# A change to a kernel

A Trainium2 kernel in raw Bass. Each change is traced through the code before it is run; then its result is given, and at the end why.

## The inputs

From the reference program:

~~~python
D_MODEL = 1024
BATCH = 1
SEQ = 512
DEPTH = 2
MEM_LEN = 256
ROPE_THETA = 10000.0
EPS = 1e-6
Q_BLOCK = 128
MAX_POS_OFFSET = 4096
DIFF_HEADS = 8
DIFF_HEAD_DIM = 64
DIFF_V_DIM = 2 * DIFF_HEAD_DIM
DIFF_QK_W = DIFF_HEADS * 2 * DIFF_HEAD_DIM
DIFF_V_W = DIFF_HEADS * DIFF_V_DIM
MLA_HEADS = 8
MLA_Q_LORA = 384
MLA_KV_LORA = 256
MLA_NOPE_DIM = 64
MLA_ROPE_DIM = 32
MLA_V_DIM = 64
MLA_QK_DIM = MLA_NOPE_DIM + MLA_ROPE_DIM
MLA_V_W = MLA_HEADS * MLA_V_DIM
CROSS_HEADS = 4
CROSS_HEAD_DIM = 128
CROSS_W = CROSS_HEADS * CROSS_HEAD_DIM
N_BRANCHES = 3
D_FF = 4 * D_MODEL
IN_SIZES = (DIFF_QK_W, DIFF_QK_W, DIFF_V_W, MLA_Q_LORA, MLA_KV_LORA + MLA_ROPE_DIM, CROSS_W, N_BRANCHES * D_MODEL)
IN_WIDTH = sum(IN_SIZES)
D_MIX = D_MODEL
W_GROUP = D_MIX // 4
HEAD_DIM = 64
ROT_DIM = HEAD_DIM // 4
ROPE_THETA_2 = 500000.0
DSA_HEADS = W_GROUP // HEAD_DIM
IDX_HEADS = 8
IDX_DIM = 32
IDX_ROT = IDX_DIM // 4
DSA_TOPK = 256
NSA_HEADS = W_GROUP // HEAD_DIM
CMP_LEN = 32
def setup_inputs(seed=0):
    out = dict(first_inputs(seed))
    for name, value in second_inputs(seed + 1).items():
        if name != "x":
            out[name + "_2"] = value
    return out
def setup_inputs(seed=0):
    import zlib
    import numpy as np
    out = dict(_drawn_inputs(seed))
    spreads = {}
    factors = {'g_mix': 4.753,
     'b_gate': 8.0,
     'diff_q_gain': 8.0,
     'diff_k_gain': 7.863,
     'diff_lambda': 3.702,
     'diff_out_gain': 7.744,
     'mla_qa_gain': 8.0,
     'mla_kva_gain': 8.0,
     'mla_q_gain': 8.0,
     'mla_k_gain': 8.0,
     'mem_gain': 8.0,
     'cross_q_gain': 8.0,
     'cross_k_gain': 8.0,
     'g_mlp': 2.876,
     'pe_cmp_2': 64.0,
     'norm_w_2': 4.89,
     'w_cmp_k_2': 8.0,
     'w_cmp_v_2': 3.893,
     'pool_scale_2': 8.0}
    for name, (base, spread) in spreads.items():
        noise = np.random.default_rng([zlib.crc32(name.encode()), seed]).standard_normal(out[name].shape)
        drawn = base * np.exp(spread * noise) if base else spread * noise
        out[name] = __import__('jax').numpy.asarray(drawn.astype(out[name].dtype))
    for name, factor in factors.items():
        out[name] = (out[name] * factor).astype(out[name].dtype)
    return out
~~~

## The kernel

This version passes the check below. Parts that the changes do not touch are left out, as marked.

~~~python
from contextlib import ExitStack
import math
import numpy as np
import concourse.bass as bass
from concourse import mybir
F32 = mybir.dt.float32
BF16 = mybir.dt.bfloat16
F32R = mybir.dt.float32r
I32 = mybir.dt.int32
ALU = mybir.AluOpType
ACT = mybir.ActivationFunctionType
AX = mybir.AxisListType
P = 128
SEQ, D, DEPTH, MEM = 512, 1024, 2, 256
TT = SEQ // P
KC = D // P
W512 = 512
EPS = 1e-6
NEG = -1e30
MARK = -3e38
DH, DHD = 8, 64
# ... lines 22 to 28 left out
NCMP, CLEN, CSTR = 31, 32, 16
# ... lines 30 to 42 left out
class Order:
    def __init__(self, groups):
        self.groups = groups
        self.names = list(groups)
        hosts = [n for n in self.names if "inside" not in groups[n] and "beside" not in groups[n]]
        self.half = {n: k % 2 for k, n in enumerate(hosts)}
        self.half |= {n: self.half[groups[n]["beside"]] for n in self.names if "beside" in groups[n]}
        self.half |= {n: 1 - self.half[groups[n]["inside"]] for n in self.names if n not in self.half}
    def index(self, name):
        return self.names.index(name)
    def emptied(self, name):
        upto = self.names[:self.index(name) + 1]
        return (sum(self.groups[n]["by"] == "act" for n in upto),
                sum(self.groups[n]["by"] == "dve" for n in upto))
def program(nc, io, out):
    ctx = ExitStack()
    with ctx:
        def sb(name, shape, dt=F32):
            return ctx.enter_context(nc.sbuf_tensor(name, shape, dt))
        def sem(name):
            return ctx.enter_context(nc.semaphore(name))
# ... lines 64 to 71 left out
            "parts": sb("weight_parts", [P, PARTS, 2, W512], F32R),
            "zero": sb("zero", [P, 1]),
            "warm": sb("warm", [P, 1]),
            "x_squares": sb("x_squares", [P, 3, TT]),
            "probs": sb("probs", [P, 3, 2, W512]),
            "probs_t": sb("probs_key_major", [P, 2, 2, W512]),
            "ident": sb("ident", [P, P]),
            "ident16": sb("ident16", [P, P], BF16),
            "causal16": sb("causal16", [P, P], BF16),
            "causal": sb("causal", [P, P]),
            "cmp16": sb("cmp_mask16", [P, TT, NCMP], BF16),
            "rope": sb("rope_tables", [P, TT, 96]),
            "small": sb("small", [P, 2128]),
# ... lines 85 to 88 left out
        assert m["arena_at"] % 32 == 0
        for name, where, at, chunks, width in (("memt", "outs_at", 4096, KC, MEM), ("ot", "arena_at", 0, 16, SEQ),
                                               ("ut", "arena_at", 0, 16, SEQ), ("latt", "outs_at", 0, 5, SEQ),
                                               ("mrg", "outs_at", 0, KC, SEQ)):
            m[name] = [nc.alloc_sbuf_tensor_at(f"{name}_{part}", [P, chunks, width], F32R,
# ... lines 94 to 103 stand in the diff
            signals[n]["slab_landed"] = [sem(f"slab_landed{i}_{n}") for i in range(SLOTS)]
        layer_sems = range(signals[0]["slab_high"].num, signals[-1]["slab_landed"][-1].num + 1)
        run_layers(nc, block_one, io, m, signals)
        nc.gpsimd.sem_clear(layer_sems)
        nc.all_engine_barrier()
        run_layers(nc, block_two, io, m, signals)
def run_layers(nc, make, io, m, signals):
# ... lines 111 to 113 left out
    with nc.Block() as block:
        @block.sync
        def _(sp):
            for part in layers:
                part.program["sync"](sp)
        @block.gpsimd
        def _(pool):
            for part in layers:
                part.program["gpsimd"](pool)
        @block.tensor
        def _(pe):
            for part in layers:
                part.program["tensor"](pe)
        @block.scalar
        def _(act):
            for part in layers:
                part.program["scalar"](act)
        @block.vector
# ... lines 132 to 208 stand in the diff
    "high_written",
    "banks_full",
    "act_emptied", "dve_emptied",
    "mean_squares", "roots",
    "small_loaded",
    "h_normed", "h_normed_act", "row_scaled", "row_squares", "x_added", "tile_full",
# ... lines 215 to 221 stand in the diff
TWO_SEMS = (
    "index_relu", "index_added", "a_ready", "b_ready", "blocks_ready", "cmp_ready", "chosen", "pooled",
    "w_small", "pool_mixed", "gated",
    "gain_landed", "left_gained", "rooted", "row_ready", "left_out", "right_out", "stored",
)
class Programs:
    def __init__(self, layer):
        self.layer, self.program = layer, {}
# ... lines 230 to 239 left out
class Layer:
    def __init__(self, nc, m, s, groups, layer, prev):
        self.nc, self.m, self.s, self.groups, self.layer, self.prev = nc, m, s, groups, layer, prev
        self.order = Order(groups)
        self.slabs = slabs_of(groups)
        self.slab_at = {key: n for n, key in enumerate(self.slabs)}
        self.last = [None, None]
        self.highs = 0
        self.high_by_act = ()
        self.first_wait = {}
    def banks(self, name):
        k = self.order.half[name]
        return self.m["ps"][:, 4 * k + (2 if "beside" in self.groups[name] else 0):4 * k + 4, :]
    def last_before(self, n, of):
        return max(k for k in range(len(self.prev.slabs)) if k % of == n % of)
# ... lines 255 to 262 stand in the diff
                sp.wait_ge(self.prev.s["slab_split"], self.last_before(n, SLOTS) + 1)
            c0, width = g["cols"]
            r0, per = g.get("row0", 0) + k * P, per_slab(g)
            src = g["w"][self.layer:self.layer + 1, r0:r0 + per * P, c0:c0 + width]
            sp.dma_start(self.m["ring"][:, n % SLOTS, 0:per * width].rearrange("p (k n) -> p k n", k=per),
                         src.rearrange("a (k p) n -> p (a k) n", p=P)).then_inc(self.s["slab_landed"][n % SLOTS], 16)
# ... lines 269 to 285 left out
    def split_slabs(self, pool, between=None):
        for n, (name, k) in enumerate(self.slabs):
            if between and (name, k) in between:
                between[name, k]()
            raw, high, low = self.parts_of(n)
            if n not in self.high_by_act:
                self.wait_slab(pool, n)
                self.nc.gpsimd.tensor_tensor(high, raw, self.m["zero"][:].broadcast_to([P, raw.shape[1]]),
                                             ALU.add).then_inc(self.s["slab_high"], 1)
            pool.wait_ge(self.s["slab_high"], n + 1)
            self.nc.gpsimd.tensor_tensor(low, raw, high.bitcast(F32), ALU.subtract).then_inc(self.s["slab_split"], 1)
    def write_slab_highs(self, act, numbers):
        for n in numbers:
            raw, high, _ = self.parts_of(n)
            self.wait_slab(act, n)
            act.wait_ge(self.s["slab_high"], n)
# ... lines 302 to 308 stand in the diff
    def begin(self, pe, name):
        half = self.order.half[name]
        if "beside" not in self.groups[name]:
            if self.last[half]:
# ... lines 313 to 315 left out
        self.last[half] = name
        if half in self.first_wait:
            pe.wait_ge(*self.first_wait.pop(half))
    def attend(self, pe, A, lo, hi, before_turns=None, projection=None, finished=None, every=1):
# ... lines 320 to 329 left out
        parts = [(0, A.scores), (3, A.turn), (4, A.weight)]
# ... lines 331 to 341 left out
    def project(self, pe, name, act, before=None):
        self.begin(pe, name)
        g, banks, parts = self.groups[name], self.banks(name), self.m["parts"]
        width, chunks, at = g["cols"][1], g["chunks"], g.get("at", 0)
        per = per_slab(g)
        for k in range(0, chunks, per):
            n = self.slab_at[name, k]
            if before and k in before:
                before[k]()
            tiles = g.get("tiles", TT) if g["major"] == "token" else width // P
            if "by_tile" in g and k + per == chunks:
                self.last_slab_by_tile(pe, g, n, k, banks, act).then_inc(self.s["banks_full"], 1)
                break
            for i, (a, b) in enumerate(((0, 0), (1, 0), (0, 1))):
                if i != 1:
                    pe.wait_ge(self.s["slab_split" if b else "slab_high"], n + 1)
                for j in range(per):
                    w, h = parts[:, n % PARTS, b, j * width:(j + 1) * width], act[a][:, at + k + j, :]
                    ends = dict(start=k + j == 0 and i == 0, stop=k + j == chunks - 1 and i == 2)
                    for t in range(tiles):
                        cut = slice(t * P, (t + 1) * P)
                        if g["major"] == "token":
                            last = self.nc.tensor.matmul(banks[:, t, 0:width], h[:, cut], w, **ends)
                        else:
                            last = self.nc.tensor.matmul(banks[:, t, :], w[:, cut], h, **ends)
            last.then_inc(self.s["banks_full" if k + per == chunks else "parts_free"], 1)
# ... lines 368 to 376 left out
    def turn(self, pe, name, tiles, per_bank=W512):
        self.begin(pe, name)
        banks = self.banks(name)
        for bank, col, src in tiles:
            width = src.shape[1]
            dst = banks[0:width, bank, col:col + P]
            if width > P // 2:
                last = self.nc.tensor.transpose(dst, src, self.m["ident"][:])
            else:
                last = self.nc.tensor.matmul(dst, src, self.m["ident"][:], start=True, stop=True)
# ... lines 387 to 405 left out
    def add_left(self, dve, name, junk, scale=None):
        v, x, sq = self.nc.vector, self.m["x"], self.m["x_squares"]
# ... lines 408 to 411 left out
            v.tensor_tensor(x[:, :, 0:W512], self.banks(name), x[:, :, 0:W512], ALU.add).then_inc(self.s["dve_emptied"], 1)
# ... lines 413 to 416 left out
    def add_right(self, dve, name, times, scale=None):
# ... lines 418 to 432 left out
        x, sq = self.m["x"], self.m["x_squares"]
# ... lines 434 to 438 left out
        v, sq = self.nc.vector, self.m["x_squares"]
# ... lines 440 to 456 left out
    def norm_last(self, act, stat, rows, dst):
        act.wait_ge(self.s["row_scaled"], 1)
        t = TT - 1
        self.nc.scalar.activation(dst[:, t, :], rows[:, t, :], ACT.Copy, scale=stat[:, t:t + 1]).then_inc(self.s["h_normed_act"], 1)
# ... lines 461 to 464 left out
    def full(self, eng, name):
        eng.wait_ge(self.s["banks_full"], self.order.index(name) + 1)
    def write_high(self, name, pieces):
        self.full(self.nc.scalar, name)
        for high, low, src, gain in pieces:
            self.nc.scalar.activation(high, src, ACT.Copy, scale=gain).then_inc(self.s["high_written"], 1)
    def write_low(self, name, pieces, per_bank=1):
        for i, (high, low, src, gain) in enumerate(pieces):
            if i % per_bank == 0:
                self.highs += per_bank
                self.nc.vector.wait_ge(self.s["high_written"], self.highs)
            last = self.nc.vector.scalar_tensor_tensor(low, src, gain, high.bitcast(F32), ALU.mult, ALU.subtract)
        last.then_inc(self.s["dve_emptied"], 1)
class Attention:
    def __init__(self, nc, m, s, units):
        self.nc, self.m, self.s, self.units = nc, m, s, units
    def round(self, i, lo, hi, parts, ahead=0):
# ... lines 482 to 491 left out
        return self.m["probs"][:, u % 3, :, 0:32 * a["tiles"]].rearrange("p j (t n) -> p j t n", n=32)[:, :, :, 0:a["width"]]
    def scores_by_tile(self, u):
        pe, a, last = self.nc.tensor, self.units[u], None
# ... lines 495 to 497 left out
        for t in range(a["tiles"]):
# ... lines 499 to 506 left out
        src = self.m["ps"][:, 2 * (u % 2):2 * (u % 2) + 2, 0:32 * a["tiles"]].rearrange("p j (t n) -> p j t n", n=32)[:, :, :, 0:a["width"]]
        out = a["stats"][:, 0]
        v.tensor_reduce(out, src, AX.X, ALU.max, negate=True)
# ... lines 510 to 512 left out
        v.tensor_tensor(self.by_tile(u), src, bc(out, [P, 2, a["tiles"], a["width"]], 3), ALU.add).then_inc(self.s["maxed"], 1)
# ... lines 514 to 525 left out
        v.tensor_tensor(p_, p_, bc(r, [P, 2, a["tiles"], a["width"]], 3), ALU.mult).then_inc(self.s["scaled"], 1)
    def turn_by_tile(self, u):
        pe, a, last = self.nc.tensor, self.units[u], None
# ... lines 529 to 533 left out
            for t in range(a["tiles"]):
# ... lines 535 to 537 left out
        pe, a, last = self.nc.tensor, self.units[u], None
# ... lines 539 to 549 left out
        if "tiles" in a:
# ... lines 551 to 563 left out
        if "tiles" in a:
# ... lines 565 to 591 left out
        if "tiles" in a:
# ... lines 593 to 595 left out
        blocks, rows = max(1, a["n"] // P), min(P, a["n"])
# ... lines 597 to 628 left out
        if "tiles" in a:
# ... lines 630 to 652 left out
        if "tiles" in a:
# ... lines 654 to 657 left out
        last = dve.tensor_reduce(out, self.m["ps"][:, 2 * (u % 2):2 * (u % 2) + 2, 0:a["n"]],
                                 AX.X, ALU.max, negate=True)
        last.then_inc(self.s["maxed"], 1)
    def exp(self, u):
# ... lines 662 to 665 left out
        if "tiles" in a:
            act.activation(self.by_tile(u), self.by_tile(u), ACT.Exp).then_inc(self.s["exped"], 1)
            return
        for j in range(2):
            last = act.activation(self.m["probs"][:, u % 3, j, 0:a["n"]],
                                  self.m["ps"][:, 2 * (u % 2) + j, 0:a["n"]], ACT.Exp,
                                  bias=self.m["negmax"][:, u % 4, j:j + 1],
                                  accum_out=self.m["rowsum"][:, u % 8, j:j + 1])
        last.then_inc(self.s["exped"], 1)
    def copy(self, u):
# ... lines 676 to 679 left out
        rows, width = min(P, a["n"]), max(P, a["n"])
        if "tiles" in a:
            rows, width = a["width"], P * a["tiles"]
        if "joined" in a:
            act.activation(self.m["probs_t"][:, u % 2, 0, 0:width], self.m["ps"][:, 4 + u % 2, 0:width],
                           ACT.Copy).then_inc(self.s["turned_copied"], 1)
            return
        act.activation(self.m["probs_t"][0:rows, u % 2, :, 0:width], self.m["ps"][0:rows, 4:6, 0:width],
                       ACT.Copy).then_inc(self.s["turned_copied"], 1)
def view(buf, at, *shape):
    size = int(np.prod(shape))
    names = "abcd"[:len(shape)]
    flat = buf[:, at:at + size]
    if len(shape) == 1:
        return flat
    return flat.rearrange(f"p ({' '.join(names)}) -> p {' '.join(names)}",
                          **{n: x for n, x in zip(names[1:], shape[1:])})
class Columns:
    def __init__(self, buf):
        self.buf, self.at = buf, 0
    def take(self, *shape):
        got = view(self.buf, self.at, *shape)
        self.at += int(np.prod(shape))
        assert self.at <= self.buf.shape[1], self.at
        return got
# ... lines 705 to 708 left out
def block_one(nc, io, m, s, layer, prev):
    tok = lambda w, c0, width, chunks=KC, by="act", **kw: dict(w=w, cols=(c0, width), chunks=chunks, major="token", by=by, **kw)
    feat = lambda w, c0, chunks=KC, by="act", **kw: dict(w=w, cols=(c0, W512), chunks=chunks, major="feature", by=by, **kw)
    turned, parts = dict(by="act"), dict(by="dve")
# ... lines 713 to 720 stand in the diff
        "dq1": tok(w_in, W512, W512, by="dve"), "dk0": tok(w_in, 2 * W512, W512, by="dve"), "dk1": tok(w_in, 3 * W512, W512),
        "lat0": tok(w_in, C_LAT, LATW // 2),
        "d_t0": dict(turned, inside="lat1"), "d_t1": dict(turned, inside="lat1"), "d_t2": dict(turned, inside="lat1"),
        "d_t3": dict(turned, inside="lat1"), "lat1": tok(w_in, C_LAT + LATW // 2, LATW // 2),
# ... lines 725 to 746 left out
    for f in range(2):
# ... lines 748 to 751 left out
        for half in range(2):
            groups[f"down{f}{half}"] = tok(io["w_mlp2"], half * W512, W512, FF // P // 2, by="dve", row0=f * FF // 2,
                                         **(dict(by_tile=True) if f and half else {}))
    L = Layer(nc, m, s, groups, layer, prev)
    full = L.full
    mk0, mv0 = L.slab_at["mk", 0], L.slab_at["mv", 0]
# ... lines 758 to 763 stand in the diff
    dv = view(arena, 16384, TT, D)
    memx = view(m["probs"][:].rearrange("p a b n -> p (a b n)"), 0, 2, D)
    memt, latt, ot, mrg, ut = m["memt"], m["latt"], m["ot"], m["mrg"], m["ut"]
    xq = view(arena, 12288, TT, W512)
    mk = view(arena, 14336, 2, W512)
    hn = view(arena, 16384, TT, D)
    xqt = view(arena, 16384, CH, SEQ)
    mkt = view(arena, 18432, CH, MEM)
    mv = view(arena, 19456, 2, W512)
# ... lines 773 to 784 left out
    sq = view(outs, 0, 4 * W512)
# ... lines 786 to 794 left out
    scratch = tabs.rearrange("p k t g d -> p (k t g d)")
    st_mem, st_h, st_d, st_lat, st_o = c.take(2), c.take(TT), c.take(TT, 32), c.take(TT, 2), c.take(TT, DH)
# ... lines 797 to 824 left out
    A = Attention(nc, m, s, units)
# ... lines 826 to 828 left out
    small = [
# ... lines 830 to 845 left out
    n_small, n_first = 16 * len(small), 1 if layer else 2
    def four(name, dst, at, gains, width=SEQ):
        return [(dst[0][:, at + c, :], dst[1][:, at + c, :], L.banks(name)[:, c, 0:width], gains(at + c)) for c in range(4)]
    col = lambda buf: (lambda k: buf[:, k:k + 1])
    split = {name: [(memt[0][:, c, :], memt[1][:, c, :], L.banks(name)[:, c // 2, (c % 2) * MEM:(c % 2 + 1) * MEM],
# ... lines 851 to 857 left out
    block = Programs(L)
    if True:
        @block.sync
        def _(sp):
# ... lines 862 to 868 stand in the diff
                pool.wait_ge(s["mla_scales"], 1)
                for src, st in ((qm, st_qm), (km, st_km)):
# ... lines 871 to 883 stand in the diff
                pe.wait_ge(s["h_normed_act"], 1)
                L.turn(pe, f"h_t{k}", [(c, t * P, hn[:, t, (4 * k + c) * P:(4 * k + c + 1) * P]) for c in range(4) for t in range(TT)])
            if layer:
# ... lines 887 to 895 stand in the diff
                pe.wait_ge(s["cross_normed"], 1)
                L.turn(pe, "xq_t", [(h, t * P, xq[:, t, h * P:(h + 1) * P]) for h in range(CH) for t in range(TT)])
            def turn_mk():
                L.turn(pe, "mk_t", [(h, t * P, mk[:, t, h * P:(h + 1) * P]) for h in range(CH) for t in range(2)])
# ... lines 900 to 936 left out
            L.project(pe, "wo0", mrg, {4 * k: lambda k=k: pe.wait_ge(s["merged"], k + 1) for k in range(2)})
# ... lines 938 to 942 left out
            def turn_left():
                L.emptied(pe, "wo0")
                turn_x(L.banks("wo0"), 0).then_inc(s["left_turned"], 1)
# ... lines 946 to 949 left out
            for f in range(2):
                for j in range(ups):
                    if f == j == 0:
                        L.project(pe, "up00", ht, {0: lambda: pe.wait_ge(s["left_split"], 1), 2: turn_right,
# ... lines 954 to 961 left out
        def _(act):
            a = nc.scalar
            emptied, root = s["act_emptied"], [0]
            def load_small(which):
                with nc.allow_non_contiguous_dma("vectors of a layer, four bytes each"):
                    for dst, src in which:
                        act.dma_start(dst, src).then_inc(s["small_loaded"], 16)
            load_small(small[:n_first])
            def roots(buf):
                root[0] += 1
                act.wait_ge(s["mean_squares"], root[0])
                a.activation(buf, buf, ACT.Sqrt).then_inc(s["roots"], 1)
            squares = [0]
            def square(name, tiles=TT):
                if squares[0]:
                    act.wait_ge(s["squares_used"], squares[0])
                squares[0] += 1
                a.activation(sq[:, 0:tiles * W512].rearrange("p (t n) -> p t n", t=tiles), L.banks(name)[:, 0:tiles, :],
                             ACT.Square).then_inc(s["squares"], 1)
            def empty(name, dst, tiles=4, width=W512):
                full(act, name)
                a.activation(dst, L.banks(name)[:, 0:tiles, 0:width], ACT.Copy).then_inc(emptied, 1)
            def scaled(name, pieces):
                full(act, name)
# ... lines 986 to 995 stand in the diff
            def high_of(name, pieces):
                full(act, name)
                for k in pieces:
# ... lines 999 to 1017 stand in the diff
            empty("xq", xq)
            roots(st_cross)
            act.wait_ge(s["lam_dots"], 1)
            a.activation(dots, dots, ACT.Exp).then_inc(s["lam_exps"], 1)
            act.wait_ge(s["small_loaded"], n_small)
            def after(g, name, following):
                first = L.slab_at[following, 0] if following else 0
                highs = (lambda a, b: L.write_slab_highs(act, range(first + a, first + b))) if following in led else lambda a, b: None
# ... lines 1026 to 1039 left out
            def square_last():
                act.wait_ge(s["squares_used"], squares[0])
                squares[0] += 1
                a.activation(sq[:, 0:TT * W512].rearrange("p (t n) -> p t n", t=TT), qk[:, :, 3 * W512:],
                             ACT.Square).then_inc(s["squares"], 1)
# ... lines 1045 to 1056 left out
            a.activation(latkv, L.banks("lat1")[:, :, rest:LATW // 2], ACT.Copy).then_inc(emptied, 1)
# ... lines 1058 to 1078 left out
            def round_out(u):
                act.wait_ge(s["weighted"], u + 1)
                h, i = units[u]["pair"], units[u]["i"]
                a.activation(od[:, i, h * P:(h + 1) * P], ps[:, 6 + u % 2, 0:P], ACT.Copy,
                             scale=m["recip"][:, u % 8, 0:1]).then_inc(s["finished"], 1)
# ... lines 1084 to 1112 left out
            for high, low, src, gain in left:
                a.activation(high, src, ACT.Copy, scale=gain).then_inc(s["high_written"], 1)
            L.square_right(act, 1, hn)
            L.write_high("h2_t1", split["h2_t1"])
            for f in range(2):
                if layer == 0 and f == 1:
                    roots(st_mem)
                    act.wait_ge(s["next_gain_loaded"], 16)
                    L.write_high("next_mem_t", split["next_mem_t"])
                for j in range(ups):
                    k = f * ups + j
                    if layer == k == 0:
                        with nc.allow_non_contiguous_dma("gains of the next layer, four bytes each"):
                            act.dma_start(*mem_gain(1)).then_inc(s["next_gain_loaded"], 16)
                    full(act, f"up{f}{j}")
                    if k >= 2:
                        act.wait_ge(s["dve_emptied"], L.order.emptied(f"up{(k - 2) // ups}{(k - 2) % ups}")[1])
# ... lines 1130 to 1134 left out
                    a.activation(ut[0][:, 4 * j:4 * j + 4, :], r, ACT.Copy).then_inc(s["high_written"], 1)
            L.square_right(act, 2, hn)
        @block.vector
        def _(dve):
            v = nc.vector
            norm, used = [0], [0]
            def rstd(buf, sizes):
# ... lines 1142 to 1146 left out
                dve.wait_ge(s["roots"], norm[0])
# ... lines 1148 to 1151 left out
            def head_sums(dst, tiles, heads, width):
                used[0] += 1
                dve.wait_ge(s["squares"], used[0])
                v.tensor_reduce(dst, sq[:, 0:tiles * heads * width].rearrange("p (t h d) -> p t h d", t=tiles, h=heads),
                                AX.X, ALU.add).then_inc(s["squares_used"], 1)
            def scale_mem():
                dve.wait_ge(s["roots"], norm[0])
                v.reciprocal(st_mem, st_mem)
                v.drain()
                for t in range(2):
                    last = v.tensor_scalar(memx[:, t, :], memx[:, t, :], st_mem[:, t:t + 1], None, ALU.mult)
                last.then_inc(s["mem_normed"], 1)
            def mean_mem(src):
# ... lines 1165 to 1181 stand in the diff
            v.drain()
            v.tensor_reduce(dots, lamw, AX.X, ALU.add).then_inc(s["lam_dots"], 1)
            v.tensor_scalar(qkg[:, 0, :], qkg[:, 0, :], DHD ** -0.5, None, ALU.mult)
            v.drain()
# ... lines 1186 to 1199 left out
            dve.wait_ge(s["lam_exps"], 1)
# ... lines 1201 to 1205 left out
            def rope_diff(g, source):
                stat = st_d[:, :, 8 * g:8 * (g + 1)]
                turns = [view(outs, 2048 + 1024 * k, TT, 8, 32) for k in range(2)]
                dst = qk[:, :, W512 * g:W512 * (g + 1)].rearrange("p t (h d) -> p t h d", h=8)
# ... lines 1210 to 1213 left out
                def products():
                    head_sums(stat, TT, 8, DHD)
                    v.drain()
                    v.tensor_scalar(stat, stat, 1.0 / DHD, EPS, ALU.mult, ALU.add).then_inc(s["mean_squares"], 1)
# ... lines 1218 to 1225 left out
                    if g < 3:
                        last.then_inc(s["dve_emptied"], 1)
                    dve.wait_ge(s["roots"], norm[0])
# ... lines 1229 to 1353 left out
                    v.tensor_tensor(merging if b == 0 else gated, L.banks(name), g, ALU.mult).then_inc(s["dve_emptied"], 1)
# ... lines 1355 to 1400 left out
def block_two(nc, io, m, s, layer, prev):
    w_in, x, ht, arena, outs, ps, ident = io["w_in_2"], m["x"], m["ht"], m["arena"], m["outs"], m["ps"], m["ident"]
    tok = lambda w, c0, width, by="act": dict(w=w, cols=(c0, width), chunks=KC, major="token", by=by)
# ... lines 1404 to 1406 left out
    groups = {
        "h_t0": by_dve, "h_t1": by_dve,
        "za0": tok(w_in, 0, A_W // 2), "za1": tok(w_in, A_W // 2, A_W // 2),
        "zb0": tok(w_in, Z_B, B_W // 2),
        "a_t0": dict(turned, inside="zb1"), "a_t1": dict(turned, inside="zb1"), "zb1": tok(w_in, Z_B + B_W // 2, B_W // 2),
        "ix10": dict(turned, inside="ag"), "ix11": dict(turned, inside="ag"), "ag": feat(Z_AGATE, 256),
# ... lines 1413 to 1419 left out
    L = Layer(nc, m, s, groups, layer, prev)
    full = L.full
# ... lines 1422 to 1437 left out
    hn = view(outs, 0, TT, D)
# ... lines 1439 to 1448 left out
    st_h, sg, top8 = c.take(TT), c.take(TT, 12), c.take(8)
    units = []
    rows = (slice(0, 64), slice(64, 128))
    for p2 in range(2):
        gates = sg[:, :, 6 * p2:6 * p2 + 6].rearrange("p i (j k) -> p k j i", j=2)
        shared = dict(pair=p2, bank=6 + p2, room=0, chunk=2 + p2)
        units.append(dict(shared, kind=0, i=0, n=TT * NCMP, tiles=TT, width=NCMP, mask=(m["cmp16"], 0), last=False,
                          q=[qbt[r, p2, :] for r in rows], k=[kcmpt[r, :] for r in rows], v=[vcmp[0:NCMP, 0:HD2]] * 2,
                          gate=gates[:, 0], stats=tile_stats[:, p2]))
        for i in (3, 0, 2, 1):
            n = (i + 1) * P
            q = [qbt[r, p2, i * P:(i + 1) * P] for r in rows]
            causal = (m["causal16"][:], i * P)
# ... lines 1462 to 1474 left out
    A = Attention(nc, m, s, units)
# ... lines 1476 to 1478 left out
    small = [(norm_w, one("norm_w_2").rearrange("a (c p) -> p (a c)", p=P))]
# ... lines 1480 to 1489 left out
    split = [[(ht[0][:, 4 * k + j, :], ht[1][:, 4 * k + j, :], L.banks(f"h_t{k}")[:, j, :], norm_w[:, 4 * k + j:4 * k + j + 1])
              for j in range(4)] for k in range(2)]
    final = layer == DEPTH - 1
    gain, left_mean = view(dup.rearrange("p k t n -> p (k t n)"), 0, D), top8[:, 0:TT]
    y, x_gained = view(arena, TT * D, TT, D), view(arena, 2 * TT * D, TT, W512)
    block = Programs(L)
    if True:
        @block.sync
        def _(sp):
# ... lines 1499 to 1505 stand in the diff
                    sp.wait_ge(s["right_out"], t + 1)
                    sp.dma_start(io["out"][0, t * P:(t + 1) * P, :], y[:, t, :]).then_inc(s["stored"], 16)
                sp.wait_ge(s["stored"], 16 * TT)
        @block.gpsimd
        def _(pool):
# ... lines 1511 to 1553 left out
        def _(pe):
# ... lines 1555 to 1619 left out
            def empty(name, pieces):
                full(act, name)
                for dst, src, func, scale in pieces:
                    last = a.activation(dst, src, func, scale=scale)
                last.then_inc(done, 1)
# ... lines 1625 to 1740 left out
                v.tensor_tensor(work[:, n - P:n], score[:, n - P:n], m["causal"][:], ALU.add)
                v.drain()
                def take():
                    v.max(top8, work[:, 0:n])
                    v.drain()
                    v.match_replace(work[:, 0:n], top8, work[:, 0:n], MARK)
                    v.drain()
# ... lines 1748 to 1802 left out
            v.tensor_scalar(left_mean, m["x_squares"][:, 0, :], 1.0 / D, EPS, ALU.mult, ALU.add)
# ... lines 1804 to 1821 left out
    causal = np.where(np.arange(P)[None, :] <= q[:, None], 0.0, NEG).astype(f)
# ... lines 1823 to 1829 left out
        ang = pos.astype(f)[:, None] * inv[None, :]
        return np.concatenate([np.cos(ang), np.sin(ang)], axis=1).astype(f)
# ... lines 1832 to 1850 left out
    arrays, io = {}, {}
# ... lines 1852 to 1854 left out
        io[name] = nc.dram_tensor(f"in_{name}", a.shape, mybir.dt.from_np(a.dtype), kind="ExternalInput").ap()
# ... lines 1856 to 1859 left out
~~~

## The check

Each version is built for the chip and then run in the instruction-level simulator with its race detector on. The run must end, and the outputs must be finite and agree with the reference within bounds. A version can fail by a data race, a semaphore race, a deadlock, NaN or inf, wrong values, a read of memory that it has not written, or a refusal by the build. The simulator fills memory that was never written with NaN and refuses most reads of bytes that still belong to an earlier tile.

## Change 1, to the kernel above

~~~diff
--- before.py
+++ after.py
@@ -94,10 +94,8 @@
                                                offset=m[where] + 4 * (at + k * chunks * width))
                        for k, part in enumerate(("high", "low"))]
         m["ps"] = ctx.enter_context(nc.psum_tensor("ps", [P, 8, W512], F32))
-        loaded, x_landed, angles, sines = (sem(n) for n in ("inputs_loaded", "x_landed", "angles_ready", "sines_ready"))
         io["out"] = out
-        mem_landed, mem_squared = sem("mem_landed"), sem("mem_squared")
-        prologue(nc, io, m, loaded, x_landed, angles, sines, mem_landed, mem_squared)
+        m["opening"] = Opening(nc, io, m, sem)
         signals = []
         for n in range(DEPTH):
             signals.append({name: sem(f"{name}_{n}") for name in SHARED_SEMS + ONE_SEMS + TWO_SEMS})
@@ -132,77 +130,85 @@
         def _(dve):
             for part in layers:
                 part.program["vector"](dve)
-def prologue(nc, io, m, loaded, x_landed, angles, sines, mem_landed, mem_squared):
-    small, rope = m["small"], m["rope"]
-    pos_i = small[:, 0:TT].bitcast(I32)
-    pos_f = small[:, TT:2 * TT]
-    freq = small[:, 16:64]
-    ang = small[:, 64:256].rearrange("p (t f) -> p t f", t=TT)
-    turns = small[:, 256:448].rearrange("p (t f) -> p t f", t=TT)
-    red = small[:, 448:832].rearrange("p (t f) -> p t f", t=TT)
-    masks = small[:, 832:832 + P + TT * NCMP]
-    C1 = 6.28125
-    C2 = float(np.float32(2 * math.pi - C1))
-    C3 = float(np.float32(2 * math.pi - C1 - C2))
-    MAGIC = 1.5 * 2 ** 23
-    PI = float(np.nextafter(np.float32(math.pi), np.float32(0)))
-    with nc.Block() as block:
-        @block.sync
-        def _(sp):
-            sp.dma_start(m["ident"][:], io["c_ident"]).then_inc(loaded, 16)
-            sp.dma_start(masks, io["c_masks"]).then_inc(loaded, 16)
-            sp.dma_start(freq, io["c_freq"].partition_broadcast(P)).then_inc(loaded, 16)
-            with nc.allow_non_contiguous_dma("positions, four bytes each"):
-                sp.dma_start(pos_i, io["positions"].rearrange("a (t p) -> p (a t)", p=P)).then_inc(loaded, 16)
-            sp.dma_start(view(m["probs"][:].rearrange("p a b n -> p (a b n)"), 0, 2, D),
-                         io["mem"].rearrange("a (t p) d -> p (a t) d", p=P)).then_inc(mem_landed, 16)
-            for t in range(2, TT):
-                sp.dma_start(m["x"][:, t, :], io["x"][0, t * P:(t + 1) * P, :]).then_inc(x_landed, 16)
-        @block.vector
-        def _(dve):
-            v = nc.vector
-            dve.wait_ge(loaded, 4 * 16)
-            v.memset(m["zero"][:], 0.0)
-            v.tensor_copy(m["ident16"][:], m["ident"][:])
-            v.tensor_copy(m["causal"][:], masks[:, 0:P])
-            v.tensor_copy(m["causal16"][:], masks[:, 0:P])
-            v.tensor_copy(m["cmp16"][:], masks[:, P:].rearrange("p (t n) -> p t n", t=TT))
-            v.tensor_copy(pos_f, pos_i)
+class Opening:
+    def __init__(self, nc, io, m, sem):
+        self.nc, self.io, self.m = nc, io, m
+        self.ident_landed, self.mem_landed, self.consts_landed = (sem(n) for n in ("ident_landed", "mem_landed", "consts_landed"))
+        self.x_landed = [sem(f"x_landed{t}") for t in range(TT)]
+        self.mem_split, self.angles, self.sines = sem("mem_split"), sem("angles_ready"), sem("sines_ready")
+        scratch = Columns(view(m["arena"], 4096, 2048))
+        self.pos_i = scratch.take(TT).bitcast(I32)
+        self.pos_f = scratch.take(TT)
+        self.freq = scratch.take(48)
+        self.ang, self.turns = scratch.take(TT, 48), scratch.take(TT, 48)
+        self.red = scratch.take(TT, 96)
+        self.masks = scratch.take(P + TT * NCMP)
+        self.mem = view(m["probs"][:].rearrange("p a b n -> p (a b n)"), 0, 2, D)
+    def load_first(self, sp):
+        sp.dma_start(self.m["ident"][:], self.io["c_ident"]).then_inc(self.ident_landed, 16)
+        for t in range(2):
+            sp.dma_start(self.mem[:, t, :], self.io["mem"][0, t * P:(t + 1) * P, :]).then_inc(self.mem_landed, 16)
+    def load_rest(self, sp):
+        for t in range(TT):
+            sp.dma_start(self.m["x"][:, t, :], self.io["x"][0, t * P:(t + 1) * P, :]).then_inc(self.x_landed[t], 16)
+        sp.dma_start(self.masks, self.io["c_masks"]).then_inc(self.consts_landed, 16)
+        sp.dma_start(self.freq, self.io["c_freq"].partition_broadcast(P)).then_inc(self.consts_landed, 16)
+        with self.nc.allow_non_contiguous_dma("positions, four bytes each"):
+            sp.dma_start(self.pos_i, self.io["positions"].rearrange("a (t p) -> p (a t)", p=P)).then_inc(self.consts_landed, 16)
+    def square_x(self, dve):
+        v, m = self.nc.vector, self.m
+        v.memset(m["x_squares"][:, 1, :], 0.0)
+        for t in range(TT):
+            dve.wait_ge(self.x_landed[t], 16)
+            rows = m["x"][:, t, :]
+            v.scalar_tensor_tensor(view(m["arena"], t * D, D), rows, 1.0, rows, ALU.mult, ALU.mult,
+                                   accum_out=m["x_squares"][:, 0, t:t + 1])
+        v.drain()
+    def square_mem(self, act):
+        for t in range(2):
+            act.wait_ge(self.mem_landed, 32)
+            last = self.nc.scalar.activation(view(self.m["arena"], 8192 + t * D, D), self.mem[:, t, :], ACT.Square,
+                                             accum_out=self.m["x_squares"][:, 2, t:t + 1])
+        return last
+    def reduce_angles(self, dve):
+        v, m = self.nc.vector, self.m
+        ang, turns, red = self.ang, self.turns, self.red
+        C1 = 6.28125
+        C2 = float(np.float32(2 * math.pi - C1))
+        C3 = float(np.float32(2 * math.pi - C1 - C2))
+        MAGIC = 1.5 * 2 ** 23
+        PI = float(np.nextafter(np.float32(math.pi), np.float32(0)))
+        dve.wait_ge(self.ident_landed, 16)
+        dve.wait_ge(self.consts_landed, 3 * 16)
+        v.tensor_copy(m["ident16"][:], m["ident"][:])
+        v.tensor_copy(m["causal"][:], self.masks[:, 0:P])
+        v.tensor_copy(m["causal16"][:], self.masks[:, 0:P])
+        v.tensor_copy(m["cmp16"][:], self.masks[:, P:].rearrange("p (t n) -> p t n", t=TT))
+        v.tensor_copy(self.pos_f, self.pos_i)
+        v.drain()
+        v.tensor_tensor(ang, self.pos_f.unsqueeze(2).broadcast_to([P, TT, 48]),
+                        self.freq.unsqueeze(1).broadcast_to([P, TT, 48]), ALU.mult)
+        v.drain()
+        for k, shift in ((0, 0.25), (1, 0.0)):
+            r = red[:, :, 48 * k:48 * (k + 1)]
+            v.tensor_scalar(turns, ang, 1 / (2 * math.pi), shift, ALU.mult, ALU.add)
             v.drain()
-            v.tensor_tensor(ang, pos_f.unsqueeze(2).broadcast_to([P, TT, 48]),
-                            freq.unsqueeze(1).broadcast_to([P, TT, 48]), ALU.mult)
+            v.tensor_scalar(turns, turns, MAGIC, None, ALU.add)
             v.drain()
-            for k, shift in ((0, 0.25), (1, 0.0)):
-                r = red[:, :, 48 * k:48 * (k + 1)]
-                v.tensor_scalar(turns, ang, 1 / (2 * math.pi), shift, ALU.mult, ALU.add)
-                v.drain()
-                v.tensor_scalar(turns, turns, MAGIC, None, ALU.add)
-                v.drain()
-                v.tensor_scalar(turns, turns, MAGIC, None, ALU.subtract)
-                v.drain()
-                for i, c in enumerate((C1, C2, C3)):
-                    v.scalar_tensor_tensor(r, turns, -c, ang if i == 0 else r, ALU.mult, ALU.add)
-                    v.drain()
-                if k == 0:
-                    v.tensor_scalar(r, r, math.pi / 2, None, ALU.add)
-                    v.drain()
-                v.tensor_scalar(r, r, PI, -PI, ALU.min, ALU.max)
-                v.drain()
-            v.memset(m["x_squares"][:, 1, :], 0.0).then_inc(angles, 1)
-        @block.scalar
-        def _(act):
-            for t in range(2):
-                act.dma_start(m["x"][:, t, :], io["x"][0, t * P:(t + 1) * P, :]).then_inc(x_landed, 16)
-            act.wait_ge(mem_landed, 16)
-            for t in range(2):
-                nc.scalar.activation(view(m["arena"], 8192 + t * D, D), view(m["probs"][:].rearrange("p a b n -> p (a b n)"), t * D, D),
-                                     ACT.Square, accum_out=m["x_squares"][:, 2, t:t + 1])
-            act.wait_ge(x_landed, 16 * TT)
-            for t in range(TT):
-                nc.scalar.activation(view(m["arena"], t * D, D), m["x"][:, t, :], ACT.Square, accum_out=m["x_squares"][:, 0, t:t + 1])
-            act.wait_ge(angles, 1)
-            nc.scalar.activation(rope[:], red, ACT.Sin)
-            nc.scalar.drain().then_inc(sines, 1)
+            v.tensor_scalar(turns, turns, MAGIC, None, ALU.subtract)
+            v.drain()
+            for i, c in enumerate((C1, C2, C3)):
+                v.scalar_tensor_tensor(r, turns, -c, ang if i == 0 else r, ALU.mult, ALU.add)
+                v.drain()
+            if k == 0:
+                v.tensor_scalar(r, r, math.pi / 2, None, ALU.add)
+                v.drain()
+            last = v.tensor_scalar(r, r, PI, -PI, ALU.min, ALU.max)
+            v.drain()
+        last.then_inc(self.angles, 1)
+    def make_sines(self, act):
+        act.wait_ge(self.angles, 1)
+        self.nc.scalar.activation(self.m["rope"][:], self.red, ACT.Sin).then_inc(self.sines, 1)
 SHARED_SEMS = (
     "slab_high", "slab_split",
     "parts_free",
@@ -215,7 +221,7 @@
     "scores", "maxed", "exped", "scaled", "turned", "turned_copied", "weighted", "finished",
 )
 ONE_SEMS = (
-    "squares", "squares_used", "next_mem_loaded", "next_gain_loaded", "lam_dots", "lam_exps",
+    "mem_squared", "squares", "squares_used", "next_mem_loaded", "next_gain_loaded", "lam_dots", "lam_exps",
     "mem_normed", "cross_normed", "latent_normed", "diff_roped", "mla_roped", "mla_scales",
     "outs_ready", "merging_done", "merged_high", "merged", "left_turned", "left_split",
 )
@@ -255,8 +261,8 @@
     def load_slabs(self, sp, between=None):
         for n, (name, k) in enumerate(self.slabs):
             g = self.groups[name]
-            if between and k == 0 and name in between:
-                between[name]()
+            if between and (name, k) in between:
+                between[name, k]()
             if n >= SLOTS:
                 sp.wait_ge(self.s["slab_split"], n - SLOTS + 1)
             elif self.prev:
@@ -302,7 +308,7 @@
             self.nc.scalar.activation(high, raw, ACT.Copy).then_inc(self.s["slab_high"], 1)
     def emptied(self, eng, name):
         a, d = self.order.emptied(name)
-        if a:
+        if a and not self.groups[name].get("alone"):
             eng.wait_ge(self.s["act_emptied"], a)
         if d:
             eng.wait_ge(self.s["dve_emptied"], d)
@@ -713,8 +719,9 @@
     w_in = io["w_in"]
     groups = {
         **({} if layer else {"mem_t": dict(parts, inside="mk")}),
-        "h_t0": dict(parts, inside="mk"), "mk": tok(io["w_mem_kv"], 0, W512, tiles=2),
-        "h_t1": dict(parts, inside="mv"),
+        **({"h_t0": dict(parts, inside="mk")} if layer else {}),
+        "mk": tok(io["w_mem_kv"], 0, W512, tiles=2),
+        **({} if layer else {"h_t0": dict(parts, inside="mv", alone=True)}), "h_t1": dict(parts, inside="mv", alone=not layer),
         "mv": tok(io["w_mem_kv"], W512, W512, tiles=2, beside="mk"),
         "xq": tok(w_in, C_XQ, W512),
         "dq0": tok(w_in, 0, W512, by="dve"), "xq_t": dict(turned, inside="dq1"), "mk_t": dict(turned, inside="dq1"),
@@ -758,6 +765,7 @@
     highs_mem = range(mk0 + 3, mv0 + KC)
     led = ("dq1", "dk0", "dk1")
     L.high_by_act = set(highs_mem) | {L.slab_at[name, 0] + k for name in led for k in range(KC)}
+    start = m["opening"]
     x, ht, arena, outs, ps, ident = m["x"], m["ht"], m["arena"], m["outs"], m["ps"], m["ident"]
     qk = view(arena, 0, TT, 2048)
     qkt = view(arena, 8192, 16, SEQ)
@@ -862,7 +870,11 @@
             def load_next_mem():
                 sp.wait_ge(s["merged"], 2)
                 sp.dma_start(memx, io["mem"].rearrange("a (t p) d -> p (a t) d", p=P)).then_inc(s["next_mem_loaded"], 16)
-            L.load_slabs(sp, {} if layer else {"up01": load_next_mem})
+            if layer:
+                L.load_slabs(sp)
+            else:
+                start.load_first(sp)
+                L.load_slabs(sp, {("mk", 2): lambda: start.load_rest(sp), ("up01", 0): load_next_mem})
         @block.gpsimd
         def _(pool):
             def scale_mla():
@@ -871,13 +883,20 @@
                     for t in range(TT):
                         nc.gpsimd.tensor_tensor(src[:, t], src[:, t], bc(st[:, t, :], [P, MH, MQK], 2),
                                                 ALU.mult).then_inc(s["mla_roped"], 1)
+            if not layer:
+                nc.gpsimd.memset(m["zero"][:], 0.0)
+                nc.gpsimd.drain()
             L.split_slabs(pool, {("gate00", 0): scale_mla})
         @block.tensor
         def _(pe):
             def when_emptied(first, second):
                 return {0: lambda: L.emptied(pe, first), 4: lambda: L.emptied(pe, second)}
             def turn_mem(name):
-                pe.wait_ge(s["mem_normed"], 2 if name == "next_mem_t" else 1)
+                if name == "next_mem_t":
+                    pe.wait_ge(s["mem_normed"], 2)
+                else:
+                    pe.wait_ge(start.ident_landed, 16)
+                    pe.wait_ge(start.mem_landed, 2 * 16)
                 L.turn(pe, name, [(c // 2, (c % 2) * MEM + t * P, memx[:, t, c * P:(c + 1) * P]) for c in range(KC) for t in range(2)])
             def turn_h(k):
                 pe.wait_ge(s["h_normed"], TT - 1)
@@ -887,9 +906,12 @@
                 prev.emptied(pe, "next_mem_t")
             else:
                 turn_mem("mem_t")
-                L.emptied(pe, "mem_t")
-            L.project(pe, "mk", memt, {7: lambda: turn_h(0)})
-            L.project(pe, "mv", memt, {5: lambda: turn_h(1)})
+            if layer:
+                L.project(pe, "mk", memt, {7: lambda: turn_h(0)})
+                L.project(pe, "mv", memt, {5: lambda: turn_h(1)})
+            else:
+                L.project(pe, "mk", memt, {k: lambda k=k: pe.wait_ge(start.mem_split, k + 1) for k in range(KC)})
+                L.project(pe, "mv", memt, {2: lambda: turn_h(0), 6: lambda: turn_h(1)})
             L.project(pe, "xq", ht, when_emptied("h_t0", "h_t1"))
             L.project(pe, "dq0", ht)
             def turn_xq():
@@ -986,10 +1008,9 @@
                 for dst, bank, rows, width, gain in pieces:
                     last = a.activation(dst, L.banks(name)[0:rows, bank, 0:width], ACT.Copy, scale=gain)
                 last.then_inc(emptied, 1)
-            if not layer:
-                roots(st_mem)
-            roots(st_h)
-            L.norm_last(act, st_h, x, hn)
+            if layer:
+                roots(st_h)
+                L.norm_last(act, st_h, x, hn)
             act.wait_ge(s["small_loaded"], n_first * 16)
             if not layer:
                 L.write_high("mem_t", split["mem_t"])
@@ -999,19 +1020,45 @@
                     high, low, src, gain = split[name][k]
                     a.activation(high, src, ACT.Copy, scale=gain).then_inc(s["high_written"], 1)
             L.write_slab_highs(act, range(mk0 + 3, mv0))
-            for k in range(4):
-                L.write_slab_highs(act, [mv0 + k])
-                high_of("h_t0", [k])
-            L.write_slab_highs(act, [mv0 + 4])
-            L.write_slab_highs(act, [mv0 + 5, mv0 + 6])
-            high_of("h_t1", [0])
-            L.write_slab_highs(act, [mv0 + 7])
-            high_of("h_t1", [1, 2, 3])
-            full(act, "mk")
-            square("mk", 2)
-            empty("mk", mk, 2)
-            full(act, "mv")
-            empty("mv", mv, 2)
+            if layer:
+                for k in range(4):
+                    L.write_slab_highs(act, [mv0 + k])
+                    high_of("h_t0", [k])
+                L.write_slab_highs(act, [mv0 + 4])
+                L.write_slab_highs(act, [mv0 + 5, mv0 + 6])
+                high_of("h_t1", [0])
+                L.write_slab_highs(act, [mv0 + 7])
+                high_of("h_t1", [1, 2, 3])
+                full(act, "mk")
+                square("mk", 2)
+                empty("mk", mk, 2)
+                full(act, "mv")
+                empty("mv", mv, 2)
+            else:
+                L.write_slab_highs(act, [mv0])
+                roots(st_h)
+                L.norm_last(act, st_h, x, hn)
+                L.write_slab_highs(act, [mv0 + 1, mv0 + 2])
+                for k in range(4):
+                    L.write_slab_highs(act, [mv0 + 3 + k])
+                    high_of("h_t0", [k])
+                L.write_slab_highs(act, [mv0 + 7])
+                high_of("h_t1", range(4))
+                start.square_mem(act).then_inc(s["mem_squared"], 1)
+                roots(st_mem)
+                act.wait_ge(s["mem_normed"], 1)
+                full(act, "mk")
+                squares[0] += 1
+                for t in range(2):
+                    last = a.activation(sq[:, t * W512:(t + 1) * W512], L.banks("mk")[:, t, :], ACT.Square,
+                                        scale=st_mem[:, t:t + 1])
+                last.then_inc(s["squares"], 1)
+                for name, dst in (("mk", mk), ("mv", mv)):
+                    full(act, name)
+                    for t in range(2):
+                        last = a.activation(dst[:, t, :], L.banks(name)[:, t, :], ACT.Copy, scale=st_mem[:, t:t + 1])
+                    last.then_inc(emptied, 1)
+                start.make_sines(act)
             load_small(small[n_first:])
             full(act, "xq")
             square("xq")
@@ -1165,17 +1212,28 @@
                 v.tensor_scalar(st_mem, src, 1.0 / D, EPS, ALU.mult, ALU.add).then_inc(s["mean_squares"], 1)
                 norm[0] += 1
             if not layer:
-                mean_mem(m["x_squares"][:, 2, 0:2])
+                dve.wait_ge(s["small_loaded"], n_first * 16)
+                for k, (high, low, src, gain) in enumerate(split["mem_t"]):
+                    if k % 2 == 0:
+                        L.highs += 2
+                        dve.wait_ge(s["high_written"], L.highs)
+                    v.scalar_tensor_tensor(low, src, gain, high.bitcast(F32), ALU.mult, ALU.subtract).then_inc(start.mem_split, 1)
+                v.drain().then_inc(s["dve_emptied"], 1)
+                start.square_x(dve)
             L.row_scales(dve, st_h)
-            if not layer:
-                scale_mem()
             norm[0] += 1
             L.norm_first(dve, st_h, norm[0], x, hn)
             dve.wait_ge(s["small_loaded"], n_first * 16)
-            if not layer:
-                L.write_low("mem_t", split["mem_t"], per_bank=2)
             for name in ("h_t0", "h_t1"):
                 L.write_low(name, split[name])
+            if not layer:
+                dve.wait_ge(s["mem_squared"], 1)
+                mean_mem(m["x_squares"][:, 2, 0:2])
+                dve.wait_ge(s["roots"], norm[0])
+                v.reciprocal(st_mem, st_mem)
+                v.drain().then_inc(s["mem_normed"], 1)
+                start.reduce_angles(dve)
+                dve.wait_ge(start.sines, 1)
             dve.wait_ge(s["small_loaded"], n_small)
             v.tensor_tensor(lamw[:, 0, :], lamv[:, 0, :], lamv[:, 1, :], ALU.mult)
             v.tensor_tensor(lamw[:, 1, :], lamv[:, 2, :], lamv[:, 3, :], ALU.mult)
@@ -1499,7 +1557,7 @@
             def load_gain():
                 L.emptied(sp, "b_t0")
                 sp.dma_start(gain, io["final_norm_w_2"].partition_broadcast(P)).then_inc(s["gain_landed"], 16)
-            L.load_slabs(sp, {"wo0": load_gain} if final else {})
+            L.load_slabs(sp, {("wo0", 0): load_gain} if final else {})
             if final:
                 for t in range(TT):
                     sp.wait_ge(s["left_out"], t + 1)
~~~

### Trace

1. The hunks in order.
   - Setup: the separate prologue, a Block of its own, becomes an `Opening` object in `m["opening"]`. It has semaphores `ident_landed`, `mem_landed`, `consts_landed`, `x_landed0..3`, `mem_split`, `angles`, `sines`. Its scratch moves from `small` to `arena` at 4096.
   - `ONE_SEMS` gains `mem_squared`.
   - `load_slabs` keys `between` by `(name, k)`.
   - `emptied` skips the `act_emptied` wait for an `alone` group.
   - `groups`: in layer 0 the order becomes mem_t, mk, h_t0, h_t1, mv, with both h groups inside mv and `alone`.
   - sync: opening loads among the slabs. gpsimd: memset of `zero`. tensor: mem_t waits for landings, and mk waits for `mem_split` per chunk. scalar: new layer 0 order, with `st_mem` applied when mk and mv leave PSUM. vector: matching order.
   - block_two: the key becomes `("wo0", 0)`.

2. Does the arena scratch overlap anything live? Its columns take 4+4+48+192+192+384+252 = 1076 of 2048, so they span 4096..5172. `square_x` writes 0..4096 and `square_mem` writes 8192..10240. `qk` is 0..8192, `qkt` 8192..16384, `mk` 14336..15360 and `hn` 16384..20480. `xq` starts at 12288. The first `qk` writes come from vector after `dve.wait_ge(start.sines, 1)`, or from scalar after `make_sines`, so `red` has been read by then. `qkt` is filled after the turns inside lat1, later on scalar than `square_mem`. No overlap in time.

3. Removed barrier: who orders each opening buffer now?
   - `zero`: gpsimd writes it and drains before `split_slabs`, its printed reader. Each core reads its own partitions.
   - `ident`: PE waits `ident_landed` 16 before mem_t; vector waits for it before `ident16`.
   - `memx`: PE and scalar both wait for 32, the full sum of the two loads, so partial counts cannot satisfy them.
   - `x[:, t]`: vector waits for its own semaphore per tile. Scalar's `norm_last` reads tile 3 after `row_scaled`, which vector raises after those waits.
   - `consts_landed`: the wait is 48 for three loads.
   - `rope`: vector waits `sines`. The masks and `ident16` are written by vector before its later work.
   - `x_squares[:, 1]` is memset and `[:, 0]` accumulated by vector, with a drain before `row_scales`.
   - `small` is no longer opening scratch, so the early small loads meet no other writer.

4. Bank order in layer 0. Hosts mk, xq, dq0 take halves 0, 1, 0; mv is beside mk in half 0 (banks 2, 3). mem_t, h_t0 and h_t1 take half 1 (banks 4..7). `banks_full` expects mem_t 1, mk 2, h_t0 3, h_t1 4, mv 5. PE turns mem_t, projects mk, turns h_t0 before mv chunk 2, turns h_t1 before chunk 6, then ends mv. The orders agree.

5. Does `alone` drop a needed wait? `emptied("h_t0")` counts a=1 (mk), d=2 (mem_t, h_t0). Scalar empties mk only after the h_t1 highs, so waiting for a=1 would block h_t1. The banks concerned are 4..7, which mk never uses. Vector's low writes read them after scalar's highs, so d alone covers both readers. xq in half 1 follows h_t1 with d=3. dq0 needs mv's plain count a=2. The inside of `begin` is left out, but the counts it would use are sound.

6. mem_t split. Scalar writes eight highs. Vector waits `high_written` 2, 4, 6, 8 and writes pieces 0..7, raising `mem_split` to 8. For chunk 0 PE waits 1; chunk 3, 4; chunk 7, 8. Each value implies that chunk's high through vector's own wait. Pieces pair as c // 2, so scalar has left a bank before vector reads it. `L.highs` is 8 before h_t0. `v.drain().then_inc(s["dve_emptied"], 1)` supplies d=1 for the first turn in half 1.

7. Is there a cycle through the slab highs? mk holds slabs 0..7, mv 8..15. gpsimd makes highs 0..2. Scalar makes 3..7, then 8, then `roots(st_h)` and `norm_last`, then 9 and 10. The h_t0 turn stands before slab 10, so it needs slabs through 9 consumed; their highs precede scalar's first wait on h_t0, except that slab 11 comes before that wait. Slab 11 can at most need an older part freed; with at least two parts that is slab 9, consumed before the turn. Slabs 12..14 go between the h_t0 pieces. h_t1 before slab 14 needs through 13. Slab 15 precedes its highs and needs at most 13. The exact `wait_slab` lines are left out, but any ring of two or more parts closes it.

8. Root counts. Vector: `row_scales` gives `mean_squares` 1 and `norm[0]` 1, then `mean_mem` gives 2. Scalar: `roots(st_h)` waits 1, `roots(st_mem)` waits 2. The same order on both sides. `square_mem` raises `mem_squared` on its second activation; vector then takes the mean, scalar the root, vector the reciprocal and a drain raising `mem_normed` to 1. Scalar waits for that before using `st_mem`. The chain alternates and ends. The later `scale_mem` raises it to 2, which next_mem_t awaits.

9. Values. The gain is per feature and stays in the split; `st_mem` is per token. mk and mv are token-major, so tokens lie on partitions and `scale=st_mem[:, t:t + 1]` is the same factor moved past a linear map. Square with a scale gives the square of the scaled value, since the Trainium skill has ACTIVATE compute `func(scale * in + bias)`. `sq` gets columns 0..1024 in the old layout, `squares[0]` becomes 1, and each name raises `act_emptied` once.

10. mv spans 19456..20480, on top of `hn` tile 3. Scalar writes it after `full(act, "mv")`, and PE completes matmuls in program order, so both h turns have ended. `memx` is still intact at `square_mem`, since attention writes `probs` much later.

11. `reduce_angles` calls `last.then_inc(self.angles, 1)` after a drain was emitted. `last` is the k=1 clamp; the k=0 half was drained earlier, so `red` is whole when scalar goes on. Does scalar wait for angles while vector waits for scalar? Vector's last need before it is `roots` 2, already given; then only loads queued at slab 2 or before. That closes.

12. `scalar_tensor_tensor` with `accum_out` should sum the squares. The similar uses in `add_left` are left out and the Trainium skill does not give its reduction; operands are legal SBUF fp32. Layer 1 keeps its old order, with `alone` False. The opening semaphores lie outside the cleared range and are not reused. About six more semaphores are needed in all.

13. Nothing found fails. The riskiest new access is PE reading `memt` chunk by chunk, closed by `pe.wait_ge(start.mem_split, k + 1)`; next is the waived act wait, closed by the disjoint banks. What remains is in unprinted lines. The forecast is a pass.

Verdict before the run: it passes the check (chance of passing: 82 in 100).

### Result

The version passed the check. It also gave the right result on a Trainium2 chip.

## Why change 1 passed

A near version deadlocked:

~~~text
DeadlockException: Deadlock detected!
simulate(): machine quiescent with 22 timeline(s) still parked — deadlock:
  core 0 I-109: parked on SemWait { wait: SyncWait { sync_type: semaphore, id: 111, ant_name: Some("slab_split_0"), wait_mode: sem_ge_imm, wait_value: Some(17), wait_reg: None }, receive_overhead_ns: 0 }
  core 0 I-1403: parked on SemWait { wait: SyncWait { sync_type: semaphore, id: 112, ant_name: Some("parts_free_0"), wait_mode: sem_ge_imm, wait_value: Some(14), wait_reg: None }, receive_overhead_ns: 35 }
[cut]
~~~

From that version to this one:

~~~diff
--- before.py
+++ after.py
@@ -309,5 +309,5 @@
     def emptied(self, eng, name):
         a, d = self.order.emptied(name)
-        if a:
+        if a and not self.groups[name].get("alone"):
             eng.wait_ge(self.s["act_emptied"], a)
         if d:
@@ -722,5 +722,5 @@
         **({"h_t0": dict(parts, inside="mk")} if layer else {}),
         "mk": tok(io["w_mem_kv"], 0, W512, tiles=2),
-        **({} if layer else {"h_t0": dict(parts, inside="mv")}), "h_t1": dict(parts, inside="mv"),
+        **({} if layer else {"h_t0": dict(parts, inside="mv", alone=True)}), "h_t1": dict(parts, inside="mv", alone=not layer),
         "mv": tok(io["w_mem_kv"], W512, W512, tiles=2, beside="mk"),
         "xq": tok(w_in, C_XQ, W512),
~~~

Change 1 turns h_t0 and h_t1 inside mv, while scalar empties mk only after `high_of("h_t1", range(4))`. Both h groups use half 1 and mk uses half 0, so h_t1 must wait until h_t0 has left banks 4..7. `emptied` counts names up to h_t0: a = 1 (mk), d = 2 (mem_t, h_t0).

In the near version `if a:` makes that wait include `act_emptied` 1. PE would hold there before turning h_t1, scalar would hold in `full(act, "h_t1")`, and mk would never be emptied. This is a cycle by the code.

The message fits. Before mv chunk 6 the printed line in `project` has raised `parts_free` 7 times for mk (its last chunk raises `banks_full`) and 6 times for mv, so 13; a wait for 14 is parked. The `slab_split_0` 17 wait is likely the loader behind it. PE's own wait is likely in the cut part.

`if a and not self.groups[name].get("alone"):` drops only the mk count. It stays safe because mk uses banks 0 and 1, and vector raises `dve_emptied` for h_t0 after waiting on `high_written`, so d covers scalar's reads too.

The trace in hindsight. Step 5 decided it: it names the block that the near version shows, "waiting for a=1 would block h_t1", and why d alone suffices. Recounted: scratch 1076, `banks_full` 1 to 5, d = 2 and 3, `mem_split` 8, six more semaphores. Step 13 put the chunk-wise `memt` read ahead of the waived wait; the near run shows that keeping the act wait deadlocks. Steps 5 and 7 rested on left-out parts of `begin` and `wait_slab`, step 12 on the unstated `accum_out` sum; the pass and the chip result settle these for this kernel.

To carry over. When a change moves one group's emptying later on an engine, recheck every cumulative count that includes it: a wait for a bank may then depend on an unrelated emptying that itself comes after the waiter. Drop that count only if another wait covers every reader of the bank.
